# A change to a kernel

A Trainium2 kernel in raw Bass. Each change is traced through the code before it is run; then its result is given, and at the end why.

## The inputs

From the reference program:

~~~python
D_MODEL = 2048
BATCH = 1
SEQ = 256
DEPTH = 1
HEAD_DIM = 128
D_MIX = D_MODEL
POOL_WIDTH = D_MIX // 4
N_POOL_GROUPS = 4
POOL_GROUP_DIM = POOL_WIDTH // N_POOL_GROUPS
POOL_WINDOWS = (2, 4, 8, 16)
ATTN_WIDTH = D_MIX // 2
N_ATTN_HEADS = ATTN_WIDTH // HEAD_DIM
LRU_WIDTH = D_MIX - POOL_WIDTH - ATTN_WIDTH
N_LRU_BLOCKS = 4
LRU_BLOCK_DIM = LRU_WIDTH // N_LRU_BLOCKS
LRU_CONV_WIDTH = 4
LRU_C = 8.0
D_FF = ((8 * D_MODEL // 3 + 255) // 256) * 256
FFN_CONV_WIDTH = 3
Q_BLOCK = 128
N_IN = POOL_WIDTH + 3 * ATTN_WIDTH + N_ATTN_HEADS + 2 * LRU_WIDTH
EPS = 1e-6
DEPTH_2 = 2
CHUNK = 64
N_MEM = 256
N_BRANCH = 4
BRANCH_WIDTH = D_MODEL // 4
N_HEADS = BRANCH_WIDTH // HEAD_DIM
IDX_HEADS = 8
IDX_DIM = 64
TOPK_MAX = 256
ROPE_BASE = 10000.0
W = BRANCH_WIDTH
SPLIT_SIZES = (W, W, W, W, IDX_HEADS * IDX_DIM, IDX_DIM, IDX_HEADS,
               W, W, W, W,
               W, W, W, W,
               W, W,
               N_BRANCH * D_MODEL)
def setup_inputs(seed=0):
    out = dict(first_inputs(seed))
    for name, value in second_inputs(seed + 1).items():
        if name != "x":
            out[name + "_2"] = value
    return out
def setup_inputs(seed=0):
    import zlib
    import numpy as np
    out = dict(_drawn_inputs(seed))
    spreads = {}
    factors = {'lru_conv_b': 4.928,
     'lru_ba': 23.192,
     'lru_bi': 8.0,
     'ffn_conv_b': 7.256,
     'qk_norm_g_2': 8.0,
     'ret_norm_g_2': 5.935,
     'hgrn_norm_g_2': 5.833}
    for name, (base, spread) in spreads.items():
        noise = np.random.default_rng([zlib.crc32(name.encode()), seed]).standard_normal(out[name].shape)
        drawn = base * np.exp(spread * noise) if base else spread * noise
        out[name] = jnp.asarray(drawn.astype(out[name].dtype))
    for name, factor in factors.items():
        out[name] = (out[name] * factor).astype(out[name].dtype)
    return out
~~~

## The kernel

This version passes the check below. Parts that the changes do not touch are left out, as marked.

~~~python
import itertools
from contextlib import ExitStack
import numpy as np
import concourse.bass as bass
from concourse import mybir
F32 = mybir.dt.float32
F32R = mybir.dt.float32r
ALU = mybir.AluOpType
ACT = mybir.ActivationFunctionType
AX = mybir.AxisListType
P = 128
S = 256
TB = S // P
D = 2048
KD = D // P
# ... lines 16 to 19 left out
RING = 4
# ... lines 21 to 25 left out
PARTS = 2
AH = D // PARTS
ADA_RING = 5
ADA_SLOTS = (14, 15, 16, 17, 18, 4, 5, 6, 7)
LAYERS = 2
# ... lines 31 to 49 left out
BEFORE = [max((v for v in range(u) if BANK[FRONT[v]] == BANK[FRONT[u]]), default=None) for u in range(len(FRONT))]
# ... lines 51 to 61 left out
BLOCKS = [q * KD + 2 * s + c for s in range(GT) for q in (1, 0) for c in range(2)]
# ... lines 63 to 66 left out
M_GATE2 = len(BLOCKS)
BLOCKS += [5 * KD + k for k in range(KD)]
CHUNKS = [(n, h) for n in range(len(BLOCKS)) for h in range(PARTS)]
EARLY = PARTS * M_GATE1
ADA_PLACE = [i % len(ADA_SLOTS) if i < EARLY else (i - EARLY) % ADA_RING for i in range(len(CHUNKS))]
# ... lines 72 to 83 left out
def layer_uses():
# ... lines 85 to 91 left out
    for kind, branch, n, tiles in order:
# ... lines 93 to 96 left out
        uses.append(Use(kind, branch, n, at, tiles, acts, dves))
        at += tiles
    assert at == LTILES
# ... lines 100 to 124 left out
NCON = _at
# ... lines 126 to 131 left out
class Steps:
# ... lines 133 to 139 left out
    def enter(self, index, per):
        self.outer.append((self.base, self.count))
        self.base = self.base + self.count + index * per
        self.count = 0
    def leave(self, trips, per):
        assert self.count == per, (self.count, per)
        base, count = self.outer.pop()
        self.base, self.count = base, count + trips * per
def build(nc, t):
    with ExitStack() as ctx:
# ... lines 150 to 165 left out
        con = sb("con_sb", [P, NCON])
# ... lines 167 to 173 left out
        def view(kb, *dims):
            n = int(np.prod(dims))
            assert int(kb * 256) + n <= 19456
# ... lines 177 to 188 left out
        def flat(v):
            names = "abcd"[:len(v.shape) - 1]
            return v.rearrange(f"p {' '.join(names)} -> p ({' '.join(names)})")
# ... lines 192 to 195 left out
        def C(name):
            return con[:, CON[name][0]:CON[name][1]]
# ... lines 198 to 224 left out
        mem_f = view(0, KD, S)
# ... lines 226 to 230 left out
        c_rows = slot(12, PARTS, AH)
# ... lines 232 to 245 left out
        mem_f1 = slot(4, KD, S)
# ... lines 247 to 249 left out
        con1 = con[:, 2 * P:2 * P + NCON1]
# ... lines 251 to 266 left out
        u_tok = view(28, TB, NW)
        g_cv = view(32, 4, S)
        a_f = view(36, 4, S)
        aT_hi = view_r(40, 4, S)
        aT_lo = view_r(44, 4, S)
        aT2_hi = view_r(48, 4, S)
        aT2_lo = view_r(52, 4, S)
        junk = view(36, TB, D)
        U = view(0, 5, TB, NW)
        QK2 = view(20, 2, NH, S)
        PT2 = view(20, NH, TB, S)
        qiT = view(20, 4, S)
        kiT = view(24, S)
        score = view(28, TB, S)
        ki2 = view(30, TB, P)
        small_u = view(31, TB, SMALL)
        br_f = view(32, 4, S)
        m_tmp = view(32, TB, NW)
        rel = view(36, IDX_HEADS, TB, S)
        sg = view(36, NB, TB, NW)
        merged = view(52, TB, D)
        yT_hi = view_r(68, 4, S)
        yT_lo = view_r(72, 4, S)
        mT_hi = view_r(0, KD, S)
        mT_lo = view_r(16, KD, S)
        rows_b = view(28, 2, TB, NW)
        rope_t = view(16, TB, NW)
        PT_b = view(28, NH, TB, S)
        T = [view(0, NH, S), view(16, NH, S), view(20, NH, S), view(24, NH, S)]
        spans = (view(10, NH * S // 4), view(8, NH * S // 2))
        A_c = view(28, NH, TB, S)
        sq_c = view(0, NH * S)
        PT_m = view(24, NH, TB, S)
        def sections_as_scores(kb):
            return view(kb, NH, TB, S)
        vec_in, con_in, late_in, cons1_in, x_in, mem1_in, band_in, fw_in, lw_in = map(
            sem, ("vec_in", "con_in", "late_in", "cons1_in", "x_in", "mem1_in", "band_in", "fw_in", "lw_in"))
        mem_in = [sem(f"mem_in{i}") for i in range(4)]
        ada_in = [sem(f"ada_in{i}") for i in range(len(ADA_SLOTS))]
        ffn_ada_in = [sem(f"ffn_ada_in{i}") for i in range(ADA_RING)]
        raw_in = [sem(f"raw_in{i}") for i in range(RING)]
        out_stored = sem("out_stored")
        hi_done, lo_done, tile_used = map(sem, ("hi_done", "lo_done", "tile_used"))
        evac_act, evac_dve = map(sem, ("evac_act", "evac_dve"))
        dve_step, act_step = map(sem, ("dve_step", "act_step"))
        section = sem("section")
        waited = sem("waited")
        c_in, c_ready, ada_used, bc_ready, mod_taken, mod2_ready = map(
            sem, ("c_in", "c_ready", "ada_used", "bc_ready", "mod_taken", "mod2_ready"))
        hT_hi_done, hm_ready, xr_ready = map(sem, ("hT_hi_done", "hm_ready", "xr_ready"))
        ssq_done, var_done, std_done = map(sem, ("ssq_done", "var_done", "std_done"))
        rows_ready, rowsT_ps, hf_done, hT_ready = map(sem, ("rows_ready", "rowsT_ps", "hf_done", "hT_ready"))
        hss_done, hstd_done, hn_ready = map(sem, ("hss_done", "hstd_done", "hn_ready"))
        T_ps, T_sb = map(sem, ("T_ps", "T_sb"))
        logit_ps, max_done, exp_done, P_T_ps, P_T_sb, o_ps = map(
            sem, ("logit_ps", "max_done", "exp_done", "P_T_ps", "P_T_sb", "o_ps"))
        silu_done, y_ready, y_T_ps, y_T_sb, y_split = map(
            sem, ("silu_done", "y_ready", "y_T_ps", "y_T_sb", "y_split"))
        bc_done = sem("bc_done")
        lam_in, lam_out = map(sem, ("lam_in", "lam_out"))
        zf_ps, zf_in, zf_out, F_ready, F_ps, F_sb, wf_hi_done, wf_ready = map(
            sem, ("zf_ps", "zf_in", "zf_out", "F_ready", "F_ps", "F_sb", "wf_hi_done", "wf_ready"))
        pool_ps, pool_sb = map(sem, ("pool_ps", "pool_sb"))
        lru_ps, lru_act, lru_dve = map(sem, ("lru_ps", "lru_act", "lru_dve"))
        ff_ps, ff_tap, ff_conv, ff_silu, aT_ready = map(
            sem, ("ff_ps", "ff_tap", "ff_conv", "ff_silu", "aT_ready"))
        small_ps, small_sb, idx_ps, idx_sb, rel_ps, rel_sb, rel_used = map(
            sem, ("small_ps", "small_sb", "idx_ps", "idx_sb", "rel_ps", "rel_sb", "rel_used"))
        rope_done, ret_ps, ret_sb = map(sem, ("rope_done", "ret_ps", "ret_sb"))
        K_ready, A_ps, A_sb = map(sem, ("K_ready", "A_ps", "A_sb"))
        merged_ready, mT_ps, mT_hi_done, mT_ready = map(
            sem, ("merged_ready", "mT_ps", "mT_hi_done", "mT_ready"))
        xb_ready, xT_ps, xT_hi_done, hk_ready, rs_ready, fg_in, x_normed = map(
            sem, ("xb_ready", "xT_ps", "xT_hi_done", "hk_ready", "rs_ready", "fg_in", "x_normed"))
        sw_hi_done, sw_ready, smallT_sb = map(sem, ("sw_hi_done", "sw_ready", "smallT_sb"))
        block = ctx.enter_context(nc.Block())
        END_A, END_B, END_C, END_M = range(1, 5)
        PER_END = 4
        A_FF, A_L, A_PER = 13, 13 + 2 * NFF, IN2 + 16
        V_OUT, V_FF, V_L, V_PER = 2, 2 + NB, 2 + NB + NB * NFF, 16 + NB
# ... lines 347 to 360 stand in the diff
            b = BANK[FRONT[u]]
            return pm_all[:, 2:4, :][:, tb, :] if b == 2 else pg[b][:, tb, :]
        AT0, AT = 2, 2
        @block.sync
# ... lines 365 to 396 stand in the diff
                    sp.dma_start(raw[:, g % RING, :],
                                 t["w"][bass.ds(group * GT + g, 1), :, :].rearrange("o p n -> (o p) n")
                                 ).then_inc(raw_in[g % RING], 16)
            with sp.Fori(G_FF, GROUPS) as group:
                tiles(group)
            tiles(GROUPS, count=RING)
            for n in range(NB):
                sp.wait_ge(xb_ready, LAYERS * NB + n + 1)
                sp.dma_start(t["out"][:, :, n * NW:(n + 1) * NW], x[:, :, n * NW:(n + 1) * NW]
                             ).then_inc(out_stored, 16)
            sp.wait_ge(out_stored, 16 * NB)
        @block.gpsimd
        def _(pool):
            pool.wait_ge(zf_ps, 1)
            pool.dma_start(band, t["band"]).then_inc(band_in, 16)
# ... lines 412 to 417 stand in the diff
                    pool.wait_ge(section, END_M)
                pool.dma_start(small_w[:, :], t["small_w"][l]).then_inc(lw_in, 16)
                pool.dma_start(lvec[:, :], t["lvec"][l]).then_inc(lw_in, 16)
                if l == 0:
                    pool.wait_ge(ff_ps, NFF * 4)
                    pool.dma_start(fg_rows, t["final_g"].partition_broadcast(P)).then_inc(fg_in, 16)
        @block.scalar
        def _(act):
            def split(group, tiles, first=False):
                for g in tiles:
                    act.wait_ge(raw_in[g % RING], 16 * (group * (GT // RING) + g // RING + 1))
                    if not first:
                        act.wait_ge(tile_used, group * GT + g - RING + 1)
                    act.activation(w_hi[:, g % RING, :, :].rearrange("p c n -> p (c n)"), raw[:, g % RING, :],
                                   ACT.Copy).then_inc(hi_done, 1)
            def take(group, b, dest, func=ACT.Copy):
                act.wait_ge(tile_used, (group + 1) * GT)
                act.activation(dest, flat(pg[b][:, :, :]), func).then_inc(evac_act, 1)
            def advance(group):
                split(group, range(4, GT))
                split(group + 1, range(4))
            def squares(occ, out):
                for tb in range(TB):
                    act.activation(out[:, tb, :], x[:, tb, :], ACT.Square,
                                   accum_out=ssq[:, tb:tb + 1]).then_inc(ssq_done, 1)
                act.wait_ge(var_done, occ + 1)
                act.activation(rstd, ssq, ACT.Sqrt).then_inc(std_done, 1)
            def head_std(occ, n):
                act.wait_ge(hss_done, occ + 1)
                act.activation(hrs[:, 0:n], hss[:, 0:n], ACT.Sqrt).then_inc(hstd_done, 1)
            def y_transposed(occ, dest, gain=None):
                for q in range(2):
                    act.wait_ge(y_T_ps, occ * 2 + q + 1)
                    for c in range(2):
                        k = 2 * q + c
                        i = act.activation(dest[:, k, :], pm[2 + q][:, c * S:(c + 1) * S], ACT.Copy,
                                           scale=1.0 if gain is None else gain[:, k:k + 1])
                    i.then_inc(y_T_sb, 1)
            def heads_T(value, banks, dest, scale=1.0):
                for i, b in enumerate(banks):
                    act.wait_ge(T_ps, value + i + 1)
                    act.activation(flat(dest[:, 2 * i:2 * i + 2, :]), pm[b][:, :], ACT.Copy,
                                   scale=scale).then_inc(T_sb, 1)
            fed = 0
            front_dest = {"mk0": mk_tok[0], "mv0": mv[:, 0, :, :], "x": Zx, "y": Zy, "p": Zp, "q0": Zq[0], "k0": Zk[0],
                          "v0": Zv[0], "q1": Zq[1], "k1": Zk[1], "v1": Zv[1], "mk1": mk_tok[1], "mv1": mv[:, 1, :, :]}
            front_takes = {F_END[u] - 1 + RING: u for u, name in enumerate(FRONT) if name in front_dest}
            def refill(p, src):
                act.activation(flat(hT_hi[:, 2 * p:2 * p + 2, :]), flat(src), ACT.Copy).then_inc(hT_hi_done, 1)
            def refill_at(g):
                p = g - RING - 88
                if p in (0, 1):
                    act.wait_ge(pool_sb, 4)
                    refill(p, y_pool[:, 2 * p:2 * p + 2, :])
                if p in (2, 3):
                    act.wait_ge(y_T_sb, 2)
                    refill(p, y_b0[:, 2 * p - 4:2 * p - 2, :])
                if p in (4, 5):
                    act.wait_ge(lru_dve, 5)
# ... lines 477 to 483 stand in the diff
                        act.wait_ge(hf_done, GT + p + 1)
                        refill(p, hf_2[:, 2 * p:2 * p + 2, :])
            def upto(t):
                nonlocal fed
                while fed < t:
                    g = fed
                    act.wait_ge(raw_in[g % RING], 16 * (g // RING + 1))
                    if g >= RING:
                        act.wait_ge(tile_used, g - RING + 1)
                    act.activation(w_hi[:, g % RING, :, :].rearrange("p c n -> p (c n)"), raw[:, g % RING, :],
                                   ACT.Copy).then_inc(hi_done, 1)
                    u = front_takes.get(g)
                    if u is not None:
                        act.wait_ge(tile_used, F_END[u])
                        act.activation(flat(front_dest[FRONT[u]]), flat(front_bank(u)), ACT.Copy
                                       ).then_inc(evac_act, 1)
                    refill_at(g)
                    fed += 1
            def rows_T(occ, q, dest, scaled):
                act.wait_ge(rowsT_ps, occ * GT + q + 1)
                for c in range(KC):
                    k = q * KC + c
                    src = pm[q % (4 if scaled else 3)][:, c * S:(c + 1) * S]
                    n = M_FF + 4 * q + c
                    if scaled:
                        i = act.activation(dest[:, k, :], src, ACT.Identity, bias=mod[:, n + 2:n + 3],
                                           scale=mod[:, n:n + 1])
                    else:
                        i = act.activation(dest[:, k, :], src, ACT.Copy)
                i.then_inc(hf_done, 1)
            def attn_at(t, occ, S_, PT):
                def exp(h):
                    act.wait_ge(max_done, occ * NH + h + 1)
                    for tb in range(TB):
                        i = act.activation(S_[:, h, tb, :], S_[:, h, tb, :], ACT.Exp,
                                           bias=nmax[:, 2 * h + tb:2 * h + tb + 1],
                                           accum_out=psum_of[:, 2 * h + tb:2 * h + tb + 1])
                    i.then_inc(exp_done, 1)
                def probs(h):
                    act.wait_ge(P_T_ps, occ * NH + h + 1)
                    act.activation(flat(PT[:, h, :, :]), pm[h][:, :], ACT.Copy).then_inc(P_T_sb, 1)
                upto(t)
                exp(0)
                upto(t + 1)
                exp(1)
                upto(t + 2)
                exp(2)
                probs(0)
                upto(t + 3)
                exp(3)
                probs(1)
                upto(t + 4)
                probs(2)
                upto(t + 5)
                probs(3)
            def broadcast(h, dest, bank):
                act.wait_ge(bc_ready, h + 1)
                at = (h % 2) * AH
                for n in range(2):
                    act.activation(dest[:, at + n * NW:at + (n + 1) * NW],
                                   pm[bank + n][:, :], ACT.Copy).then_inc(bc_done, 1)
            for p in range(4):
# ... lines 546 to 553 stand in the diff
            act.activation(t8[:, 4:12], t8[:, 4:12], ACT.Exp).then_inc(lam_out, 1)
            act.activation(spl[:, 0:4], spl[:, 4:8], ACT.Exp).then_inc(lam_out, 1)
# ... lines 556 to 562 stand in the diff
                if q == 3:
                    head_std(0, 8)
                rows_T(0, q, hf_1, False)
            upto(19)
            heads_T(0, (1, 2), mk_T[:, 0, :, :], scale=V("mk_g")[:, 0:1])
            def refill_mixed(s):
                act.wait_ge(tile_used, 2 * GT + s + 1)
                act.wait_ge(mod_taken, s + 1)
                for c in range(2):
                    k = 2 * s + c
                    act.activation(hT_hi[:, k, :], hf_1[:, k, :], ACT.Identity, bias=mod[:, 4 * s + 2 + c:4 * s + 3 + c],
                                   scale=mod[:, 4 * s + c:4 * s + c + 1])
                for c in range(2):
                    k = 2 * s + c
                    i = act.activation(hf_1[:, k, :], hf_1[:, k, :], ACT.Identity,
                                       bias=mod[:, 4 * s + 2 + c:4 * s + 3 + c],
                                       scale=mod[:, 4 * s + c:4 * s + c + 1])
                i.then_inc(hT_hi_done, 1)
            for s in range(5):
                upto((23, 24, 25, 26, 29)[s])
                refill_mixed(s)
            upto(31)
            head_std(1, 8)
            upto(33)
            refill_mixed(5)
            upto(35)
            act.wait_ge(fw_in, 32)
            act.activation(flat(wf_hi), flat(w_f), ACT.Copy).then_inc(wf_hi_done, 1)
            upto(37)
            heads_T(2, (0, 1), mk_T[:, 1, :, :], scale=V("mk_g")[:, 1:2])
            upto(38)
            refill_mixed(6)
            upto(43)
            refill_mixed(7)
            upto(52)
            act.wait_ge(zf_in, 1)
            act.activation(logf, logf, ACT.Exp).then_inc(zf_out, 1)
            act.wait_ge(zf_out, 1)
            act.activation(logf, logf, ACT.Ln, bias=1.0).then_inc(zf_out, 1)
            upto(54)
            for q in range(2):
                act.wait_ge(lru_ps, q + 1)
                for c in range(2):
                    b = 2 * q + c
                    i = act.activation(X_[:, b, :], pm[2 + q][:, c * S:(c + 1) * S], ACT.Identity,
                                       bias=V("conv_b")[:, b:b + 1], scale=V("conv_w")[:, 4 * b + 3:4 * b + 4])
                i.then_inc(lru_act, 1)
            for q in range(2):
                act.wait_ge(lru_ps, q + 3)
                act.activation(flat(Y_)[:, q * NW:(q + 1) * NW], pm[q][:, :], ACT.Copy).then_inc(lru_act, 1)
            upto(59)
            for q in range(2):
                act.wait_ge(pool_ps, q + 1)
                act.activation(flat(pool_d[:, 2 * q:2 * q + 2, :]), pm[q][:, :],
                               ACT.Copy).then_inc(pool_sb, 1)
            for gate, (dst, bias) in enumerate(((GR, "ba"), (GI, "bi"))):
                upto(61 + gate)
                act.wait_ge(lru_ps, gate + 5)
                for b in range(4):
                    i = act.activation(dst[:, b, :], pm[2 - 2 * gate + b // 2][:, (b % 2) * S:(b % 2 + 1) * S],
                                       ACT.Sigmoid, bias=V(bias)[:, b:b + 1])
                i.then_inc(lru_act, 1)
            upto(65)
            act.wait_ge(F_ps, 1)
            act.activation(flat(F_t), pm[0][:, 0:TB * 8], ACT.Copy, scale=-1.0).then_inc(F_sb, 1)
            act.wait_ge(lru_dve, 2)
            act.activation(flat(A_), flat(GR), ACT.Exp).then_inc(lru_act, 1)
            act.activation(flat(TH), flat(GR), ACT.Tanh, scale=-1.0).then_inc(lru_act, 1)
            upto(66)
            for q in range(2):
                act.wait_ge(pool_ps, q + 3)
                for c in range(2):
                    g = 2 * q + c
                    i = act.activation(y_pool[:, g, :], pm[2 + q][:, c * S:(c + 1) * S], ACT.Copy,
                                       scale=V("pool_scale")[:, g:g + 1])
                i.then_inc(pool_sb, 1)
            upto(69)
            heads_T(4, (0, 1), QK1[:, 0, :, :], scale=SCALE)
            act.wait_ge(lru_dve, 3)
            act.activation(flat(TH), flat(TH), ACT.Sqrt).then_inc(lru_act, 1)
# ... lines 643 to 743 left out
            for l in range(LAYERS):
# ... lines 745 to 767 left out
                def upto(t):
                    nonlocal fed
                    while fed < t:
                        split((tile0 + fed) // GT, (fed % GT,))
                        use = TAKES.get(fed)
                        fed += 1
                        if use is not None:
                            take_use(use)
# ... lines 776 to 902 left out
        def _(pe):
# ... lines 904 to 908 left out
            def group(G, b, lhs, piece=None):
                for g in range(GT):
                    if piece is not None:
# ... lines 912 to 959 left out
            def y_T(occ, rows):
                pe.wait_ge(y_ready, occ + 1)
                transposes(rows, (2, 3), y_T_ps)
            def broadcast(h, bank):
                first = (M_GATE1, M_GATE1 + 8, M_GATE2, M_GATE2 + 8)[h]
                pe.wait_ge(ada_used, PARTS * (first + 8))
# ... lines 966 to 970 left out
            def upto(t):
                nonlocal done
                while done < t:
                    u, j = F_TILES[done]
                    before = BEFORE[u]
                    if j == 0 and before is not None:
                        if FRONT[before].startswith("o"):
                            pe.wait_ge(evac_dve, V_OUT + before - F_OUT + 1)
                        else:
                            pe.wait_ge(evac_act, F_ACTS[before])
                    if j == 0 and FRONT[u] == "p":
                        pe.wait_ge(T_sb, 2)
                    if FRONT[u] == "mk0" and j % 2 == 0:
                        pe.wait_ge(hT_ready, P_MEM0 + j // 2 + 1)
                    if FRONT[u] in ("x", "o0", "mv1"):
                        pe.wait_ge(hT_ready, {"x": P_MIX, "o0": P_Y, "mv1": P_MEM1}[FRONT[u]] + j + 1)
                    pe.wait_ge(lo_done, done + 1)
                    for c in range(KC):
                        k = j * KC + c
                        for tb in range(TB):
                            i = passes(front_bank(u, tb), hT, k, tb, done % RING, c, k == 0, k == KD - 1)
                    i.then_inc(tile_used, 1)
                    done += 1
# ... lines 994 to 1180 left out
                def upto(t):
                    nonlocal done
                    while done < t:
                        u = USE_AT[done]
                        use = USES[u]
                        j = done - use.first
                        b = (l * len(USES) + u) % 2
                        if j == 0:
                            if u < 2:
                                pe.wait_ge(evac_dve, v0 - 1 + u)
                            elif USES[u - 2].kind in ("col", "gate"):
                                pe.wait_ge(evac_act, evac0 + USES[u - 2].acts)
                            else:
                                pe.wait_ge(evac_dve, v0 + USES[u - 2].dves)
                        if use.kind == "branch":
                            lhs = (yT_hi, yT_lo)
                            if j == 0 and use.n == 0:
                                pe.wait_ge(section, end + END_A + use.branch)
                        elif use.kind == "out":
                            lhs = (mT_hi, mT_lo)
                            if use.n == 0 and j % 2 == 0:
                                pe.wait_ge(mT_ready, l * NB + j // 2 + 1)
                        else:
                            lhs = hT
                            if u == 0 and j % 2 == 0:
                                pe.wait_ge(hk_ready, l * NB + j // 2 + 1)
                        pe.wait_ge(lo_done, tile0 + done + 1)
                        for c in range(KC):
                            k = j * KC + c
                            for tb in range(TB):
                                i = passes(pg[b][:, tb, :], lhs, k, tb, done % RING, c, k == 0,
                                           k == use.tiles * KC - 1)
                        i.then_inc(tile_used, 1)
                        done += 1
# ... lines 1215 to 1353 left out
        def _(dve):
# ... lines 1355 to 1361 left out
            def advance(group, weigh=None):
                for i in range(GT):
                    split(group + (i >= 4), ((i + 4) % GT,))
                    if weigh is not None:
# ... lines 1366 to 1386 left out
            def by_head(out, src, scal, n, sem_=None):
                v = lambda a: a.rearrange("p (n d) -> p n d", d=HD)
                i = tt(v(out), v(src), scal.unsqueeze(2).to_broadcast([P, n, HD]), ALU.mult)
                if sem_ is None:
# ... lines 1391 to 1394 left out
            def attn_out(o_value, o, final=None):
                for tb in range(TB):
                    dve.wait_ge(o_ps, o_value + tb + 1)
                    scal = rsum.rearrange("p (h a) -> p a h", a=TB)[:, tb, :]
                    last = tb == 1 and final is not None
                    by_head(o[:, tb, :], pm[tb][:, :], scal, NH, final if last else None)
            dve.sem_inc(evac_dve, 2)
            def weigh(i):
# ... lines 1403 to 1412 left out
                dve.tensor_tensor_reduce(chunk, chunk, c_rows[:, h, :], 1.0, start, ALU.mult, ALU.add,
                                         mod[:, n:n + 1]).then_inc(ada_used, 1)
            def gain_stage(s):
                dve.wait_ge(ada_used, 4 * PARTS * (s + 1))
# ... lines 1417 to 1430 left out
            step.settle()
            tt(spl[:, 4:8], V("lam"), t8[:, 12:16], ALU.min).then_inc(lam_in, 1)
            step(ts(t8[:, 12:16], t8[:, 12:16], 0.0, None, ALU.max))
            fed = 0
            weighs = {}
            for i in range(PARTS * M_GATE2):
                weighs.setdefault(WEIGH_FEEDS[i], []).append(i)
            outs_at = {F_END[F_OUT + n] - 1 + RING: n for n in range(NB)}
            def lower(base, p, src):
                dve.wait_ge(hT_hi_done, base + p + 1)
                k = 2 * p
                tt(flat(hT_lo[:, k:k + 2, :]), flat(src), flat(hT_hi[:, k:k + 2, :]).bitcast(F32), ALU.subtract
                   ).then_inc(hT_ready, 1)
            def refill_at(g):
                p = g - RING - 88
                if p in (0, 1):
                    lower(P_Y, p, y_pool[:, 2 * p:2 * p + 2, :])
                if p in (2, 3):
                    lower(P_Y, p, y_b0[:, 2 * p - 4:2 * p - 2, :])
                if p in (4, 5):
                    lower(P_Y, p, y_lru[:, 2 * p - 8:2 * p - 6, :])
                p = g - RING - 120
                if 0 <= p < GT:
                    lower(P_MEM1, p, mem_f1[:, 2 * p:2 * p + 2, :])
                for p in range(2 * (g - FT), 2 * (g - FT) + 2):
                    if 0 <= p < GT:
                        lower(P_FF, p, hf_2[:, 2 * p:2 * p + 2, :])
            def residual(n):
                dve.wait_ge(tile_used, F_END[F_OUT + n])
                dve.wait_ge(bc_done, 4)
                xs = x[:, :, n * NW:(n + 1) * NW]
                gb = gate_1[:, n * NW:(n + 1) * NW].unsqueeze(1).to_broadcast([P, TB, NW])
                tt(o_tmp, front_bank(F_OUT + n), gb, ALU.mult).then_inc(evac_dve, 1)
                dve.wait_ge(evac_dve, V_OUT + n + 1)
                tt(xs, xs, o_tmp, ALU.add).then_inc(xr_ready, 1)
                dve.wait_ge(xr_ready, n + 1)
            def upto(t):
                nonlocal fed
                while fed < t:
                    g = fed
                    dve.wait_ge(hi_done, g + 1)
                    tt(flat(w_lo[:, g % RING, :, :]), raw[:, g % RING, :],
                       flat(w_hi[:, g % RING, :, :]).bitcast(F32), ALU.subtract).then_inc(lo_done, 1)
                    if g in outs_at:
                        residual(outs_at[g])
                    for i in weighs.get(g, ()):
                        if i == 0:
                            dve.wait_ge(c_ready, 1)
                        weigh(i)
                    refill_at(g)
                    fed += 1
            def mem_squares(l):
                dve.wait_ge(evac_act, F_ACTS[FRONT.index(f"mk{l}")])
                head_squares(flat(mk_tok[l]), flat(mk_sq[l]), 0, 8)
                ts(hss[:, 0:8], hss[:, 0:8], 1.0 / HD, EPS, ALU.mult, ALU.add).then_inc(hss_done, 1)
            def mem_normed(l):
                dve.wait_ge(hstd_done, l + 1)
                step(dve.reciprocal(hrs[:, 0:8], hrs[:, 0:8]))
                step.settle()
                by_head(flat(mk_tok[l]), flat(mk_tok[l]), hrs[:, 0:8], 8, hn_ready)
            def mixed_low(s):
                lower(P_MIX, s, hf_1[:, 2 * s:2 * s + 2, :])
            def lower_4(p, src):
                dve.wait_ge(hT_hi_done, p + 1)
                k = 4 * (p % 4)
                tt(flat(hT_lo[:, k:k + 4, :]), flat(src[:, k:k + 4, :]), flat(hT_hi[:, k:k + 4, :]).bitcast(F32),
                   ALU.subtract).then_inc(hT_ready, 1)
            def attn_at(t, occ, S_, mask, forget):
                for h in range(NH):
                    upto(t + h)
                    dve.wait_ge(logit_ps, occ * NH + h + 1)
                    for tb in range(TB):
                        step(stt(S_[:, h, tb, :], pm[h][:, tb * S:(tb + 1) * S],
                                 F_t[:, tb, forget + h:forget + h + 1], mask[:, tb, :], ALU.add, ALU.add))
                    step.settle()
                    dve.tensor_reduce(nmax[:, 2 * h:2 * h + 2], S_[:, h, :, :], AX.X, ALU.max,
                                      negate=True).then_inc(max_done, 1)
                upto(t + 6)
                dve.wait_ge(exp_done, (occ + 1) * NH)
                step(dve.reciprocal(rsum, psum_of))
# ... lines 1511 to 1517 stand in the diff
            step(dve.memset(F_row, 0.0))
            for tb in range(TB):
                i = ts(diag[:, tb, :], ident, rstd[:, tb:tb + 1], None, ALU.mult)
                if tb == 0:
                    step(i)
                    step.settle()
                else:
                    i.then_inc(rows_ready, 1)
            dve.wait_ge(lam_out, 3)
            step(tt(spl[:, 0:4], spl[:, 0:4], t8[:, 12:16], ALU.add))
            step.settle()
            step(ts(spl[:, 0:4], spl[:, 0:4], -8.0, None, ALU.mult))
            step(tt(t8[:, 0:4], t8[:, 4:8], t8[:, 8:12], ALU.add))
            step.settle()
            step(dve.reciprocal(t8[:, 0:4], t8[:, 0:4]))
            step.settle()
            step(tt(t8[:, 4:8], t8[:, 4:8], t8[:, 0:4], ALU.mult))
            step(tt(t8[:, 8:12], t8[:, 8:12], t8[:, 0:4], ALU.mult))
            step.settle()
            step(tt(lb[:, 0:4], t8[:, 4:8], t8[:, 4:8], ALU.subtract))
            step(tt(lb[:, 4:8], t8[:, 4:8], t8[:, 8:12], ALU.add))
            step.settle()
            step(tt(lb[:, 4:8], lb[:, 4:8], t8[:, 4:8], ALU.subtract))
            upto(14)
            mem_squares(0)
            upto(15)
            mem_normed(0)
            for s in range(4):
                upto(20 + s)
                gain_stage(s)
            for s in range(3):
                upto(24 + s)
                mixed_low(s)
            gain_stage(4)
            upto(27)
            mixed_low(3)
            upto(30)
            mixed_low(4)
            gain_stage(5)
            mem_squares(1)
            upto(32)
            mem_normed(1)
            upto(34)
            mixed_low(5)
            upto(35)
            gain_stage(6)
            upto(36)
            dve.wait_ge(wf_hi_done, 1)
            tt(flat(wf_lo), flat(w_f), flat(wf_hi).bitcast(F32), ALU.subtract).then_inc(wf_ready, 1)
            upto(39)
            mixed_low(6)
            upto(40)
            gain_stage(7)
            upto(44)
            mixed_low(7)
            upto(51)
            dve.wait_ge(fw_in, 32)
            dve.wait_ge(zf_ps, 1)
            step(ts(zf, pm[0][0:8, 0:S], b_f, None, ALU.add))
            step.settle()
            stt(logf, zf, -1.0, zf, ALU.mult, ALU.min).then_inc(zf_in, 1)
            upto(53)
            dve.wait_ge(zf_out, 2)
            step(stt(logf, zf, 0.0, logf, ALU.min, ALU.subtract))
            step.settle()
            dve.tensor_tensor_scan(F_row[0:8, :], ones[0:8, 0:1].to_broadcast([8, S]), logf, 0.0, ALU.mult, ALU.subtract
                                   ).then_inc(F_ready, 1)
            upto(55)
            dve.wait_ge(lru_act, 2)
            for k in (2, 1, 0):
                d = 3 - k
                for b in range(4):
                    src = pm[2 + b // 2][:, (b % 2) * S:(b % 2 + 1) * S]
                    step(stt(X_[:, b, d:], src[:, 0:S - d], V("conv_w")[:, 4 * b + k:4 * b + k + 1],
                             X_[:, b, d:], ALU.mult, ALU.add))
                step.settle()
            dve.sem_inc(lru_dve, 1)
            upto(62)
            dve.wait_ge(lru_act, 5)
            for b in range(4):
# ... lines 1598 to 1629 left out
            attn_out(0, o1, final=y_ready)
            attn_at(97, 1, S1, causal, 4)
            upto(106)
            attn_out(2, o1, final=y_ready)
# ... lines 1634 to 1637 left out
            dve.wait_ge(ada_used, PARTS * M_GATE2)
            scales = mod[:, M_FF:M_GATE2].rearrange("p (s c) -> p s c", c=4)[:, :, 0:2]
# ... lines 1640 to 1679 left out
            G2 = PARTS * M_GATE2
# ... lines 1681 to 1755 left out
            dve.wait_ge(late_in, 16)
# ... lines 1757 to 1768 left out
            for l in range(LAYERS):
# ... lines 1770 to 1799 left out
                def upto(t):
                    nonlocal fed
                    while fed < t:
                        split((tile0 + fed) // GT, (fed % GT,))
                        use = ENDS.get(fed - RING)
                        fed += 1
                        if use is not None and use.kind == "branch":
                            merge(use)
                        elif use is not None and use.kind == "out":
                            add_out(use)
                def attn_at(t, occ, S_, mask):
                    for h in range(NH):
                        upto(t + h)
                        dve.wait_ge(logit_ps, occ * NH + h + 1)
                        for tb in range(TB):
                            src = pm[h][:, tb * S:(tb + 1) * S]
                            if mask is not None:
# ... lines 1817 to 1826 left out
                def branch_out(n, o, z, t):
                    dve.wait_ge(silu_done, l * 4 + n + 1)
                    tt(flat(o), flat(o), flat(z), ALU.mult).then_inc(y_ready, 1)
# ... lines 1830 to 2050 left out
def constants():
    s = np.arange(S)
    con = np.zeros((P, NCON), np.float32)
    def put(name, v):
        con[:, CON[name][0]:CON[name][1]] = np.asarray(v, np.float64).reshape(P, -1)
# ... lines 2056 to 2081 left out
    return con, con1, band.reshape(P, -1)
# ... lines 2083 to 2087 left out
def kernel(**inputs):
# ... lines 2089 to 2095 left out
    memory = [column_tiles(a["w_mem_kv_2"][l]) for l in range(LAYERS)]
    out1 = column_tiles(a["w_out"][0][order])
    stream = [memory[0], memory[1][:GT]]
# ... lines 2099 to 2101 left out
    stream.append(memory[1][GT:])
# ... lines 2103 to 2112 left out
    for l in range(LAYERS):
# ... lines 2114 to 2117 left out
        small.append(part[5].reshape(KD, P, SMALL).transpose(1, 0, 2).reshape(P, -1))
# ... lines 2119 to 2123 left out
        stream.append(column_tiles(a["w_out_2"][l]))
    stream.append(np.zeros((RING, P, KC * NW), np.float32))
# ... lines 2126 to 2137 left out
    con, con1, band = constants()
    arrays = {
        "x": a["x"][0].reshape(TB, P, D).transpose(1, 0, 2),
        "mem_T": a["mem_2"][0].T.reshape(KD, P, S).transpose(1, 0, 2),
# ... lines 2142 to 2149 left out
        "vec": vec, "lvec": lvec, "con": con, "con1": con1, "band": band.reshape(P, TB, 4, S),
# ... lines 2151 to 2159 left out
~~~

## The check

Each version is built for the chip and then run in the instruction-level simulator with its race detector on. The run must end, and the outputs must be finite and agree with the reference within bounds. A version can fail by a data race, a semaphore race, a deadlock, NaN or inf, wrong values, a read of memory that it has not written, or a refusal by the build. The simulator fills memory that was never written with NaN and refuses most reads of bytes that still belong to an earlier tile.

## Change 1, to the kernel above

~~~diff
--- before.py
+++ after.py
@@ -347,14 +347,15 @@
         HN0, HN = 2, 4
         P_MEM0, P_MIX, P_Y, P_MEM1, P_FF = 0, 4, 12, 20, 28
         FRONT_SSQ = TB + TB * NB
-        EARLY_FEEDS = [2 + 38 * i // EARLY for i in range(EARLY)]
-        WEIGH_FEEDS = EARLY_FEEDS + [44 + 87 * n // 96 for n in range(PARTS * M_GATE2 - EARLY)]
+        EARLY_FEEDS = [max(2 + 38 * i // EARLY, 4 + i // 2) for i in range(EARLY)]
+        WEIGH_FEEDS = EARLY_FEEDS + [44 + 68 * n // 80 for n in range(80)] + [112 + 19 * n // 16 for n in range(16)]
+        assert len(WEIGH_FEEDS) == PARTS * M_GATE2
         BY_SP = max(i for i, before in enumerate(ADA_BEFORE) if before is None or before < len(WEIGH_FEEDS) - 12) + 1
         def chunk_turns():
             turns = {}
             for i in range(BY_SP):
                 before = ADA_BEFORE[i]
-                turns.setdefault(min(4, i) if before is None else WEIGH_FEEDS[before] + RING, []).append(i)
+                turns.setdefault(3 + i // 2 if before is None else WEIGH_FEEDS[before] + RING, []).append(i)
             return turns
         CHUNK_TURNS = chunk_turns()
         def front_bank(u, tb=slice(None)):
@@ -365,32 +366,37 @@
         def _(sp):
             def tile(g, index):
                 sp.dma_start(raw[:, g % RING, :], t["w"][index]).then_inc(raw_in[g % RING], 16)
+            def memory(p):
+                sp.dma_start(mem_f[:, 4 * p:4 * p + 4, :], t["mem_T"][:, 4 * p:4 * p + 4, :]).then_inc(mem_in[p], 16)
             for g in range(FT):
                 if g >= RING:
                     sp.wait_ge(lo_done, g - RING + 1)
-                else:
-                    sp.dma_start(mem_f[:, 4 * g:4 * g + 4, :], t["mem_T"][:, 4 * g:4 * g + 4, :]
-                                 ).then_inc(mem_in[g], 16)
+                if g == 0:
+                    memory(0)
                 tile(g, g)
                 if g == 0:
-                    sp.dma_start(flat(c_rows), t["c"].partition_broadcast(P)).then_inc(c_in, 16)
                     sp.dma_start(vec[:, :], t["vec"]).then_inc(vec_in, 16)
                     sp.dma_start(con[:, 0:2 * P], t["con"][:, 0:2 * P]).then_inc(con_in, 16)
+                if g in (1, 3, 5):
+                    memory((g + 1) // 2)
+                if g == 2:
+                    sp.dma_start(flat(c_rows), t["c"].partition_broadcast(P)).then_inc(c_in, 16)
                 for i in CHUNK_TURNS.get(g, ()):
                     if ADA_BEFORE[i] is not None:
                         sp.wait_ge(ada_used, ADA_BEFORE[i] + 1)
                     sp.dma_start(ada_at[ADA_PLACE[i]], t["w_ada"][i]).then_inc(ada_in[ADA_PLACE[i]], 16)
-                if g == 6:
-                    sp.dma_start(x[:, :, :], t["x"]).then_inc(x_in, 16)
-                if g == 26:
+                if g in (7, 8):
+                    sp.dma_start(x[:, g - 7, :], t["x"][:, g - 7, :]).then_inc(x_in, 16)
+                if g == 27:
                     sp.dma_start(b_f, t["b_f"]).then_inc(fw_in, 16)
                     sp.dma_start(small_w[:, 0:KD * 8 + 8 * P], t["front_w"]).then_inc(fw_in, 16)
+                if g == 46:
                     sp.dma_start(con1, t["con1"]).then_inc(cons1_in, 16)
                     sp.dma_start(pool_w, t["pool_w"]).then_inc(cons1_in, 16)
-                if g == 112:
+                if g in (112, 114, 116, 118):
+                    p = (g - 112) // 2
                     sp.wait_ge(y_ready, 2)
-                    sp.dma_start(mem_f1, t["mem_T"]).then_inc(mem1_in, 16)
-                    sp.dma_start(con[:, 2 * P:], t["con"][:, 2 * P:]).then_inc(late_in, 16)
+                    sp.dma_start(mem_f1[:, 4 * p:4 * p + 4, :], t["mem_T"][:, 4 * p:4 * p + 4, :]).then_inc(mem1_in, 16)
             def tiles(group, count=GT):
                 for g in range(count):
                     sp.wait_ge(lo_done, group * GT + g - RING + 1)
@@ -412,6 +418,8 @@
             for i in range(BY_SP, len(CHUNKS)):
                 pool.wait_ge(ada_used, ADA_BEFORE[i] + 1)
                 pool.dma_start(ada_at[ADA_PLACE[i]], t["w_ada"][i]).then_inc(ffn_ada_in[ADA_PLACE[i]], 16)
+            pool.wait_ge(y_ready, 2)
+            pool.dma_start(con[:, 2 * P:], t["con"][:, 2 * P:]).then_inc(late_in, 16)
             pool.wait_ge(lru_ps, 6)
             for l in range(LAYERS):
                 if l:
@@ -477,7 +485,7 @@
                     refill(p, y_lru[:, 2 * p - 8:2 * p - 6, :])
                 p = g - RING - 120
                 if 0 <= p < GT:
-                    act.wait_ge(mem1_in, 16)
+                    act.wait_ge(mem1_in, 16 * (p // 2 + 1))
                     refill(p, mem_f1[:, 2 * p:2 * p + 2, :])
                 for p in range(2 * (g - FT), 2 * (g - FT) + 2):
                     if 0 <= p < GT:
@@ -546,8 +554,8 @@
                 act.wait_ge(mem_in[p], 16)
                 act.activation(flat(hT_hi[:, 4 * p:4 * p + 4, :]), flat(mem_f[:, 4 * p:4 * p + 4, :]), ACT.Copy
                                ).then_inc(hT_hi_done, 1)
-                upto(p + 1)
-                if p == 0:
+                upto(2 * p + 2)
+                if p == 1:
                     act.wait_ge(c_in, 16)
                     act.activation(flat(c_rows), flat(c_rows), ACT.Silu).then_inc(c_ready, 1)
             act.wait_ge(lam_in, 1)
@@ -556,7 +564,7 @@
             act.wait_ge(lam_out, 2)
             act.activation(spl[:, 0:4], spl[:, 0:4], ACT.Ln, bias=1.0).then_inc(lam_out, 1)
             upto(11)
-            act.wait_ge(x_in, 16)
+            act.wait_ge(x_in, 32)
             squares(0, sq_1)
             for q in range(GT):
                 upto(14 + q // 3)
@@ -1511,7 +1519,7 @@
                 step.settle()
             for p in range(4):
                 lower_4(P_MEM0 + p, mem_f)
-                upto(p + 1)
+                upto(2 * p + 2)
             upto(11)
             row_norm(0, TB)
             dve.wait_ge(con_in, 16)
~~~

### Trace

1. The hunks, in order.
- Feeds: `EARLY_FEEDS` and `WEIGH_FEEDS` change, so `turns` changes; the first use of each of the nine ada slots becomes `3 + i // 2`.
- Sync queue: `mem_T` pieces move to g = 0, 1, 3, 5 (`mem_in[p]`), `c_rows` to g = 2, x is split over g = 7, 8 (`x_in`), the `fw_in` pair moves to 27, and the `cons1_in` pair to 46. `mem_f1` becomes four DMAs at 112, 114, 116, 118, all on `mem1_in`.
- Gpsimd: the `late_in` load of `con[:, 2 * P:]` is issued here, after the ada loop and `y_ready` 2.
- Scalar: `mem1_in` is waited at `16 * (p // 2 + 1)`, the opening loop uses `upto(2 * p + 2)`, silu of `c_rows` sits at p = 1, and `x_in` is waited at 32.
- Vector: the opening loop uses `upto(2 * p + 2)`.

2. Are the feed lists the right length and monotone? The line defining M_GATE1 is left out. `GT` = 8 stages with 4 blocks each give 32 blocks, and the later 96 entries fit EARLY = 64 and PARTS * M_GATE2 = 160. The early feeds start 4, 4, 5, 5, 6, 6, 7, 7, 8, 8, where `4 + i // 2` wins, and end at 2 + 38*63//64 = 39. The middle runs from 44 to 44 + 68*79//80 = 111. The tail runs from 112 to 112 + 19*15//16 = 129. The lists never descend and total 160, so the assert holds on this reading. The old last feed was 130.

3. Can the sync engine and the vector engine block each other over chunks? Chunks 0, 1 go at g = 3, and their weighs at feed 4. Chunks 2, 3 go at g = 4 for feed 5, chunks 6, 7 at g = 6 for feed 7, and chunk 8 at g = 7 for feed 8. Chunk 9 reuses the slot of chunk 0: turn 4 + 4 = 8, `ada_used` at least 1, weigh at feed 8. Reaching g = 8 needs `lo_done` 5, which precedes weigh 0 in feed 4, and of the chunks weigh 0 needs only chunk 0, already issued. In general the turn is the feed of an earlier chunk plus RING, and g may run up to the current feed plus 4. A chunk is therefore issued no later than the vector engine needs it. Middle trip: chunk 64 has place 0, whose previous user is 63 (63 % 9 = 0), giving turn 43 against feed 44. Last sync chunk: a predecessor below 148 has feed at most 112 + 19*3//16 = 115, so its turn is 119, below the end of the front tiles. No cycle appears.

4. Do the gain stages still find their sums? `gain_stage(s)` waits for 8(s+1). Stage 3 after `upto(23)` needs weigh 31, at feed max(20, 19) = 20. Stage 4 after `upto(26)` needs weigh 39, at feed 25. Stage 7 after `upto(40)` needs weigh 63, at feed 39. Each falls inside its bound. The first gate broadcast needs 80 weighs, the last at 44 + 68*15//80 = 56; the second needs 96, at 70. Both come before the residuals.

5. Does the opening loop deadlock? Scalar, p = 0: `mem_in[0]`, refill, feeds 0, 1. p = 1: `mem_in[1]` was issued at g = 1, then feeds 2, 3, `c_in` (issued at g = 2), silu, `c_ready`. p = 2: `mem_in[2]` from g = 3, then feeds 4, 5, which wait `tile_used` 1 and 2. TensorE tiles 0 and 1 need `hT_ready` 1 and `lo_done` 1, 2, which the vector engine gives in its p = 0 trip. p = 3: `mem_in[3]` comes at g = 5, which needs `lo_done` 2, already given. Feeds 6, 7 need `tile_used` 3, 4, hence `hT_ready` 2, from the vector trip p = 1. The vector engine reaches feed 4 in `upto(6)` and waits `c_ready`, which scalar gives before its own p = 2 trip. The hi refill for p = 2 precedes feed 4 on the vector side too, and scalar gives it after only `mem_in[2]`. The chain moves forward.

6. Is x complete before it is read? Two DMAs raise `x_in` by 16 each and the printed wait is 32, the whole total, so it does not matter which finishes first. Both are issued by g = 8, needing `lo_done` 5, before scalar's stop after `upto(11)`. Any other wait on `x_in` is left out.

7. Do the postponed constants arrive in time? `fw_in` at g = 27 is first waited in the printed text after `upto(35)`, at the full 32. `cons1_in` at 46 has its waits left out. The printed pool and LRU work starts at feed 54 or later. Nothing printed contradicts it.

8. Does moving `late_in` overwrite constants still in use, or hang? The overwrite still has `pool.wait_ge(y_ready, 2)` in front and is issued no earlier than that same condition allowed. It also stands after the pool's ada loop, whose last `ada_used` waits fall in the FFN stage. The vector engine's printed `dve.wait_ge(late_in, 16)` stands after the `G2` weighing region, so there is no printed cycle. The lines between are left out.

9. Which bytes does each `mem1_in` wait protect? DMA p writes `mem_f1[:, 4p:4p+4, :]`, and each adds 16 to the one semaphore. The refill runs at feed g = 124 + p, reads `mem_f1[:, 2p:2p+2, :]` and waits 16, 16, 32, 32, 48, 48, 64, 64 for p = 0..7. Rows 0..3 need DMA 0, rows 4..7 need DMA 1, so the row arithmetic is right provided the DMAs complete in order.

10. Does anything enforce that order? Between the DMAs the sync queue waits on `lo_done` (111 before 114, 113 before 116, 115 before 118), on `ada_used` for the chunks and on `y_ready` 2, already met. None of these depends on `mem1_in`, whose first wait is at scalar feed 124. Tile 124 itself is issued by the same queue after g = 118. When scalar waits for 16, all four DMAs may be in flight. The Trainium skill's DMA page says completion is not FIFO per issuing engine, and that two DMAs sharing one semaphore can fill each other's count. Value 16 can thus be reached with engine completions from DMAs 0 to 3 while part of DMA 0 is missing. The waits for 32 and 48 have the same fault; only 64 is the full total.

11. Could the raw tiles' waits order it indirectly? Scalar has waited `raw_in[g % RING]` for tiles issued after these DMAs, but each is a separate DMA with its own semaphore, and same-queue completion is no substitute. The vector-side `lower(P_MEM1, p, mem_f1...)` waits only `hT_hi_done`, so it inherits the same weak guard. The suspicion stands.

12. Weighing: the schedule, the feeds and the opening loop hold up on the printed lines. The changed `act.wait_ge(mem1_in, 16 * (p // 2 + 1))` is a partial wait on a semaphore fed by four unordered DMAs, which exists on every schedule as a wait that different increments can meet. An unordered read of `mem_f1` is the same fault seen from memory. The forecast is a semaphore race reported at the `mem1_in` waits.

Verdict before the run: it fails with a semaphore race (chance of passing: 10 in 100).

### Result

The version passed the check. It also gave the right result on a Trainium2 chip.

## Why change 1 passed

A near version deadlocked:

~~~text
DeadlockException: Deadlock detected!
simulate(): machine quiescent with 46 timeline(s) still parked — deadlock:
  core 0 I-1003: parked on SemWait { wait: SyncWait { sync_type: semaphore, id: 157, ant_name: Some("hss_done"), wait_mode: sem_ge_imm, wait_value: Some(2), wait_reg: None }, receive_overhead_ns: 8 }
  core 0 I-17193: parked on SemWait { wait: SyncWait { sync_type: semaphore, id: 143, ant_name: Some("ada_used"), wait_mode: sem_ge_imm, wait_value: Some(48), wait_reg: None }, receive_overhead_ns: 7 }
[cut]
~~~

From that version to this one:

~~~diff
--- before.py
+++ after.py
@@ -348,5 +348,5 @@
         P_MEM0, P_MIX, P_Y, P_MEM1, P_FF = 0, 4, 12, 20, 28
         FRONT_SSQ = TB + TB * NB
-        EARLY_FEEDS = [4 + 36 * i // EARLY for i in range(EARLY)]
+        EARLY_FEEDS = [max(2 + 38 * i // EARLY, 4 + i // 2) for i in range(EARLY)]
         WEIGH_FEEDS = EARLY_FEEDS + [44 + 68 * n // 80 for n in range(80)] + [112 + 19 * n // 16 for n in range(16)]
         assert len(WEIGH_FEEDS) == PARTS * M_GATE2
~~~

The place that decides is the vector engine's program order around `gain_stage(5)`. It runs after `upto(30)`, so only feeds 0 to 29 are done, and `dve.wait_ge(ada_used, 4 * PARTS * (s + 1))` asks for 48. The same engine supplies those increments in `weigh(i)`, so weigh 47 must sit at feed 29 or earlier.

`EARLY_FEEDS = [max(2 + 38 * i // EARLY, 4 + i // 2) for i in range(EARLY)]` gives max(2 + 27, 27) = 29, which fits with no feed to spare. The near version's `4 + 36 * i // EARLY` gives 4 + 26 = 30. There the engine would wait for a weigh that it issues only later. That matches the parked `ada_used` wait for 48. `mem_squares(1)` follows that wait, so `head_std(1, 8)` never gets its second `hss_done`, the other parked wait. The rule comes from the code's order and the message.

The partial `mem1_in` waits also hold. The refill at feed 124 or later first waits for its own tile's `raw_in`. That tile is issued on the same sync queue after all four `mem_f1` loads. Each spans 128 partitions, so 16 engines. The Trainium skill's DMA page says each engine's increment lands only after all its earlier writes. The page still advises a wait on the first DMA's own semaphore.

The trace in hindsight. Step 11 went wrong: "each is a separate DMA with its own semaphore, and same-queue completion is no substitute". It was assumed that a later tile's completion says nothing about earlier loads. The DMA page's example of completion that is not FIFO is a later DMA on fewer engines. `upto` waits for `raw_in` of the tile before `refill_at(g)`, and both tile and loads use all 16 engines, so the strongly ordered increments cover `mem_f1`. Step 10 erred with it: at scalar's wait for 16 the four loads cannot still be in flight. Step 12 turned this into the forecast.

Step 4 closed too early. It computed stages 3, 4 and 7, then wrote "Each falls inside its bound", skipping stage 5. Weigh 47 at feed 29 against `upto(30)` should have been computed, as should weigh 55 at feed 34 against `upto(35)`. Stages 4, 6 and 7 also have no spare feed (25, 34 and 39), which it did not remark.

To carry over. When work is redistributed over feeds, compute the feed of the last increment for every wait that the same engine reaches in program order, not a sample. Before calling a partial DMA wait a race, check whether a full wait on a later DMA, issued on the same queue and spread over the same 16 engines, already covers the data.
